# A change to a kernel

A Trainium2 kernel in raw Bass. Each change is traced through the code before it is run; then its result is given, and at the end why.

## The inputs

From the reference program:

~~~python
D_MODEL = 1024
BATCH = 1
SEQ = 1024
DEPTH = 1
LRU_WIDTH = 5 * D_MODEL // 4
LRU_BLOCKS = 16
LRU_BLOCK = LRU_WIDTH // LRU_BLOCKS
CONV_WIDTH = 4
LRU_C = 8.0
RW_HEAD = 64
RW_WIDTH = D_MODEL
RW_HEADS = RW_WIDTH // RW_HEAD
RW_DECAY_LORA = 64
RW_AAA_LORA = 64
RW_MV_LORA = 32
RW_GATE_LORA = 160
RW_LN_EPS = 64e-5
ATT_HEAD = 64
ATT_HEADS = D_MODEL // ATT_HEAD
ATT_KV_HEADS = ATT_HEADS // 4
ATT_GROUP = ATT_HEADS // ATT_KV_HEADS
ATT_WIDTH = ATT_HEADS * ATT_HEAD
KV_WIDTH = ATT_KV_HEADS * ATT_HEAD
WINDOW = 128
BLOCK = 128
D_FF = -(-8 * D_MODEL // (3 * 256)) * 256
N_BRANCH = 3
RMS_EPS = 1e-6
QK_EPS = 1e-6
NEG_INF = -1e30
RW_SIZES = (RW_WIDTH, RW_WIDTH, RW_WIDTH, RW_DECAY_LORA, RW_AAA_LORA, RW_GATE_LORA)
RW_COLS = sum(RW_SIZES)
RW_POINTS = tuple(int(v) for v in np.cumsum(RW_SIZES)[:-1])
IN_SIZES = (LRU_WIDTH, LRU_WIDTH, RW_COLS, ATT_WIDTH, KV_WIDTH, KV_WIDTH, N_BRANCH * D_MODEL)
IN_COLS = sum(IN_SIZES)
~~~

The reference program's inputs, by name, type and shape:

~~~text
x: float32 [1, 1024, 1024]
c: float32 [1, 1024]
w_ada: float32 [1, 1024, 6144]
b_ada: float32 [1, 6144]
w_in: float32 [1, 1024, 10528]
conv_w: float32 [1, 4, 1280]
conv_b: float32 [1, 1280]
lru_wa: float32 [1, 16, 80, 80]
lru_ba: float32 [1, 1280]
lru_wx: float32 [1, 16, 80, 80]
lru_bx: float32 [1, 1280]
lru_lambda: float32 [1, 1280]
w_lru_o: float32 [1, 1280, 1024]
rw_mu: float32 [1, 3360]
rw_w0: float32 [1, 1024]
rw_w2: float32 [1, 64, 1024]
rw_a0: float32 [1, 1024]
rw_a2: float32 [1, 64, 1024]
rw_g2: float32 [1, 160, 1024]
rw_kk: float32 [1, 1024]
rw_ka: float32 [1, 1024]
rw_rk: float32 [1, 1024]
rw_ln_w: float32 [1, 1024]
rw_ln_b: float32 [1, 1024]
rw_v0: float32 [0, 1024]
rw_v1: float32 [0, 1024, 32]
rw_v2: float32 [0, 32, 1024]
w_rw_o: float32 [1, 1024, 1024]
q_gain: float32 [1, 64]
k_gain: float32 [1, 64]
sinks: float32 [1, 16]
w_att_o: float32 [1, 1024, 1024]
w_out: float32 [1, 1024, 1024]
w_ffn_in: float32 [1, 1024, 5632]
w_ffn_out: float32 [1, 2816, 1024]
~~~

## The kernel

This version passes the check below. Parts that the changes do not touch are left out, as marked.

~~~python
import math
from contextlib import ExitStack
import numpy as np
import concourse.bass as bass
from concourse import mybir
F32 = mybir.dt.float32
F32R = mybir.dt.float32r
I32 = mybir.dt.int32
ALU = mybir.AluOpType
ACT = mybir.ActivationFunctionType
AX = mybir.AxisListType
P = 128
T = 1024
# ... lines 14 to 17 left out
LRU_G = 5
# ... lines 19 to 23 left out
CHUNK = 64
CHUNKS = T // CHUNK
LEVELS = int(math.log2(CHUNK))
# ... lines 27 to 41 left out
C_ID, C_BD, C_ONE, C_ATT, C_AM, C_E2, C_RST, C_LV = 0, 128, 256, 384, 896, 1024, 1088, 2112
C_N = C_LV + 2 * LEVELS * CHUNK
# ... lines 44 to 91 left out
        self.before = i * PER[name] + at
        self.loads = i * (PER[name] // 2) + at // 2 - STREAM_START // 2
def build(nc, a, out):
    ctx = ExitStack()
    with ctx:
        def sb(name, shape, dt=F32):
            return ctx.enter_context(nc.sbuf_tensor(name, shape, dt))
        def sem(name):
            return ctx.enter_context(nc.semaphore(name))
        def dram(name, rows):
            return nc.dram_tensor(name, (rows, T), F32, kind="Internal").ap()
        y_a, y_b, y_c, gates = dram("y_a", LRU_W), dram("y_b", RW_W), dram("y_c", D), dram("gates_sig", 3 * D)
        x_hi = sb("x_hi", [P, KT, T], F32R)
        x_lo = sb("x_lo", [P, KT, T], F32R)
# ... lines 106 to 119 stand in the diff
        headsum = keep[:, C_BD:C_BD + P]
        ones = keep[:, C_ONE:C_ONE + P]
        def carve(sizes):
            at, got = 0, {}
            for name, n in sizes:
                got[name] = arena[:, at:at + n]
                at += n
            assert at <= ARENA, at
            return got
# ... lines 129 to 136 left out
        s_wsplit = sem("weights_split")
# ... lines 138 to 142 left out
        def made_by(engine, *names):
            got = [sem(n) for n in names]
            engine_sems[engine] += got
            return got if len(got) > 1 else got[0]
# ... lines 147 to 159 left out
                  "PE": sem("pe_waits_passed")}
        def wait_alone(eng):
            eng.sem_inc(passed[eng.engine.name], 1)
        def upto(n):
            return max(n, 0) + 1 if isinstance(n, int) else n + 1
# ... lines 165 to 167 left out
        def load_block(sp, blk, src, width):
            n = src.shape[1] * width
            dst = w_raw[:, blk.slot, 0:n].rearrange("p (k m) -> p k m", m=width)
            sp.wait_ge(s_wsplit, upto(blk.before - 1))
            wait_alone(sp)
            sp.dma_start(dst, src).then_inc(s_w[blk.slot], 16)
        def split_block(pool, blk, n):
# ... lines 175 to 180 left out
            nc.gpsimd.tensor_tensor(lo, raw, hi.bitcast(F32), ALU.subtract).then_inc(s_wsplit, 1)
        def three_passes(dst, w, x, first, last):
            (wh, wl), (xh, xl) = w, x
            n = len(dst)
            for m, (wp, xp) in enumerate(((wh, xh), (wh, xl), (wl, xh))):
                for h in range(n):
                    ins = nc.tensor.matmul(dst[h], wp, xp[h], start=first and m == 0, stop=last and m == 2)
            return ins
        def dense(pe, blk, width=P, tiles=KT, first=0, ready=None, after=None, used=None):
            pe.wait_ge(s_wsplit, upto(blk.before + 1))
            dst = [ps[0:width, 2 * blk.slot + h, :] for h in range(2)]
# ... lines 192 to 221 left out
        def load_parameters(act):
            for src, dst in (("rw_w0", PR_W0), ("rw_a0", PR_A0), ("rw_kk", PR_KK), ("rw_ka", PR_KA), ("rw_rk", PR_RK),
                             ("rw_ln_w", PR_LNW), ("rw_ln_b", PR_LNB)):
                act.dma_start(row_rw[dst:dst + 8, :], a[src][0].rearrange("(t p) -> t p", p=P)).then_inc(s_par, 16)
# ... lines 226 to 229 left out
            for src, dst in (("conv_b", LP_CB), ("lru_ba", LP_BA), ("lru_bx", LP_BX), ("lru_lambda", LP_LAM)):
                act.dma_start(row_lru[dst:dst + LRU_T, :], a[src][0].rearrange("(t p) -> t p", p=P)).then_inc(s_par, 16)
            act.dma_start(sinks_b, a["sinks"].broadcast_to([P, 16])).then_inc(s_par, 16)
        gain_sem = sem("gains_loaded")
        def load_gains(sp):
            for col, name in ((0, "q_gain"), (1, "k_gain")):
# ... lines 236 to 243 stand in the diff
        al, rt = rw["ar"][:, 0:T], rw["ar"][:, T:2 * T]
        chunked = lambda ap: ap.rearrange("p (c n) -> p c n", c=CHUNKS)
        ar = rw["ar"].rearrange("p (s c n) -> p c s n", s=2, c=CHUNKS)
        scratch = arena[:, rw_at["t1"]:rw_at["t1"] + 4 * T]
        tk = scratch.rearrange("p (c q n) -> p c q n", c=CHUNKS, q=4)
        TK_V, TK_B, TK_K, TK_A = range(4)
        am = rw["am"].rearrange("p (c q n) -> p c q n", c=CHUNKS, q=4)
        AM_BA, AM_BR, AM_KA, AM_KR = range(4)
        xx = rw["xx"].rearrange("p (o c n) -> p o c n", o=2, c=CHUNKS)
        y1 = chunked(rw["y1"])
        gt, qq, ffm, SS = chunked(rt), chunked(rw["bn"]), chunked(rw["kt"]), chunked(al)
        HEADS = (slice(0, 64), slice(64, 128))
        def batch(B):
            return slice(B * BATCH, (B + 1) * BATCH)
        def blocks_of(ap, lv, odd):
# ... lines 259 to 269 stand in the diff
        (r_tk, r_am, r_x0, r_y1, r_xu, r_ak, r_w, r_qmg, r_s, r_y) = made_by(
            "pe", "tokens_major_done", "pair_products_done", "level0_product_done", "level_product_done", "level_update_done", "ak_v_done",
            "solve_done", "q_m_and_g_done", "state_done", "y_batch_done")
        (a_xp, a_sa, a_sqk, a_gate, a_g, a_exp, a_f, a_wa) = made_by(
            "act", "rw_stream_copied", "rw_sigmoids_ready", "rw_kk_squared", "gate_ready", "rw_g_ready",
            "rw_exponentials", "rw_state_scale", "rw_lora_in_ready")
# ... lines 276 to 282 stand in the diff
        lr = carve([("xp", T + 8), ("xa", LRU_G * T), ("ga", T), ("gx", T), ("aa", T), ("a2", T), ("gy", T), ("ya", T),
                    ("gw", LRU_G * 4 * P), ("ada", 2 * 1024), ("acc", 1024), ("halo", 2 * T)])
        LRU_ARENA = 14 * T + 8 + 20 * P + 2048 + 1024
        halo = lr["halo"].rearrange("p (s n) -> p s n", s=2)
        HALO_DONE = (1, 3, 5, 7, 8)
        l_halo = made_by("act", "lru_halo_ready")
# ... lines 289 to 298 left out
        l_ev, l_sa, l_rt, l_exp = made_by("act", "lru_block_evacuated", "lru_gates_ready", "lru_root_ready", "lru_decay_ready")
        l_pe, l_ada = made_by("pe", "lru_gates_done", "ada_sums_taken")
# ... lines 301 to 394 left out
        def _(sp):
# ... lines 396 to 401 left out
            for part, (n0, n1) in enumerate(ADA_PARTS):
                for n in range(n0, n1):
# ... lines 404 to 406 left out
                    sp.dma_start(ada_w0[:, n % ADA_SLOTS, :], src).then_inc(s_ada[part], 16)
# ... lines 408 to 410 left out
            sp.dma_start(rw["am"][:, 0:C_N - C_AM], a["consts"][:, C_AM:C_N]).then_inc(s_mask, 16)
            w2, a2, g2 = a["rw_w2"][0], a["rw_a2"][0], a["rw_g2"][0]
            with sp.Fori(0, PAIRS) as i:
                for c in range(3):
                    load_block(sp, Block("rwkv", c, i), cols(w_in, COL_RW + c * RW_W + i * P, P), P)
                sp.wait_ge(r_g, upto(i))
                wait_alone(sp)
# ... lines 418 to 424 stand in the diff
                for nm, q in (("lru_wa", 0), ("lru_wx", 1)):
                    for b, side, r0, r1, br, o0, o1, bo in PIECES_OF[j]:
                        src = a[nm][0, bass.ds(g * 8 + b, 1), br:br + r1 - r0, bo:bo + o1 - o0].rearrange("o n m -> (o n) m")
                        sp.dma_start(gw[r0:r1, j, q, abs(side), o0:o1], src).then_inc(s_gw[j], 16)
            with sp.Fori(0, TURNS["lru"]) as g:
                for c, (kind, j) in enumerate(LRU_ORDER):
# ... lines 431 to 447 left out
            for gg in range(GROUPS):
                b = Block("att", 3 * gg)
                dst = w_raw[:, b.slot, :].rearrange("p (k s m) -> p k s m", k=KT, s=2)
                sp.wait_ge(s_wsplit, upto(b.before - 1))
                for s in range(2):
                    src = cols(w_in, COL_K + 256 * s + HEAD * gg, HEAD)
                    sp.dma_start(dst[:, :, s, :], src).then_inc(s_w[b.slot] if s else s_kfirst, 16)
# ... lines 455 to 494 left out
            def load_down(blk, turn, part):
                rows = wo[bass.ds(turn * (2 * P), 2 * P), part * 512:(part + 1) * 512].rearrange("(k p) m -> p k m", p=P)
# ... lines 497 to 499 left out
            with sp.Fori(0, TURNS["ffn"]) as i:
                for part in range(2):
                    sp.wait_ge(m_ss, upto(3 + part))
# ... lines 503 to 507 left out
            for part in range(2):
                load_up(Block("ffn_last", part), 2 * TURNS["ffn"] + 1, part)
            for part in range(2):
                load_down(Block("ffn_last", 2 + part), TURNS["ffn"], part)
# ... lines 512 to 516 left out
        def _(pool):
            seed(pool, "pool")
            def split_turns(name, sizes):
                with pool.Fori(0, TURNS[name]) as i:
                    for c, n in enumerate(sizes):
                        split_block(pool, Block(name, c, i), n)
            for c, n in enumerate((1024, 1024, 256)):
                split_block(pool, Block("lora", c), n)
# ... lines 525 to 532 stand in the diff
            split_turns("lru", [1024] * (2 * LRU_G))
            for c in range(PER["att"]):
                if c % 3 == 0:
                    pool.wait_ge(s_kfirst, (c // 3 + 1) * 16)
# ... lines 537 to 547 left out
        def _(pe):
            mm = nc.tensor.matmul
# ... lines 550 to 575 left out
            for k in range(KT):
# ... lines 577 to 580 left out
                for blk in lora:
                    w = [t[:, blk.slot, k * P:(k + 1) * P] for t in (w_hi, w_lo)]
                    x = [[t[:, k, h * 512:(h + 1) * 512] for h in range(2)] for t in (x_hi, x_lo)]
                    ins = three_passes([ps[:, 2 * blk.slot + h, :] for h in range(2)], w, x, k == 0, k == KT - 1)
# ... lines 585 to 587 left out
            dense(pe, Block("lora", 2), width=32)
            pe.wait_ge(a_xp, upto(2))
            def sums(dst_bank, lhs, x):
                for h in range(2):
                    ins = mm(ps[:, dst_bank + h, :], lhs, x[:, h * 512:(h + 1) * 512], start=True, stop=True)
                return ins
# ... lines 594 to 600 stand in the diff
                    mm(ps[:, 4 + h, :], rw["lw"][0:64, :], rw["wa"][0:64, hs], start=True, stop=True)
                    ins = mm(ps[:, 6 + h, :], rw["lw"][64:128, :], rw["wa"][64:128, hs], start=True, stop=True)
                ins.then_inc(r_lwa, 1)
                pe.wait_ge(a_gate, upto(i * 3))
# ... lines 605 to 607 left out
                def key_squares(k):
# ... lines 609 to 612 left out
                    if k < 4:
                        for c in range(CHUNKS // 4 * k, CHUNKS // 4 * (k + 1)):
                            for hp in HEADS:
                                ins = mm(ps[hp, 4, c:c + 1], rw["bv"][hp, c * CHUNK:(c + 1) * CHUNK], ones[hp, 0:1], start=True, stop=True)
                        if k == 3:
                            ins.then_inc(r_kks, 1)
# ... lines 619 to 626 stand in the diff
                dense(pe, Block("rwkv", 3, i), after=key_squares)
                pe.wait_ge(a_xp, upto(XP0 + i * 3 + 3))
                dense(pe, Block("rwkv", 4, i))
                pe.wait_ge(v_kn, upto(i * 2 + 1))
# ... lines 631 to 635 left out
                each = [[(c, h, hp) for c in range(B * BATCH, (B + 1) * BATCH) for h, hp in enumerate(HEADS)] for B in range(2)]
                for B in range(2):
# ... lines 638 to 640 left out
                    for j in range(4 * B, 4 * B + 4):
                        tok = slice(j * P, (j + 1) * P)
                        for q, src in enumerate((rw["v"], rw["bn"], rw["kt"], al)):
                            ins = pe.transpose(ps[:, j, q * P:(q + 1) * P], src[:, tok], ident)
                    ins.then_inc(r_tk, 1)
                for quarter in range(4):
# ... lines 647 to 649 left out
                    for c in range(4 * quarter, 4 * quarter + 4):
                        for src, at in ((rw["bn"], 0), (rw["kt"], 2 * CHUNK)):
                            for hp in HEADS:
                                dst = ps[hp, c // 2, c % 2 * 256 + at:c % 2 * 256 + at + 2 * CHUNK]
# ... lines 654 to 691 left out
                for B in range(2):
                    pe.wait_ge(v_xu, upto(xu_count(i, LEVELS - 1, B, 1)))
# ... lines 694 to 750 left out
            def lru_gates(g, j):
# ... lines 752 to 758 left out
                rows = slice(0 if j + 1 < LRU_G else 64, P if j > 0 else 64)
                for q in range(2):
                    for h in range(2):
                        hs = slice(h * 512, (h + 1) * 512)
# ... lines 763 to 980 left out
            def down(name, c0, i, turn):
                pe.wait_ge(m_hl, upto(turn * 2 + 2))
                for m in range(8):
# ... lines 984 to 990 left out
                    dst = [ps[:, 4 + 2 * (m % 2) + h, :] for h in range(2)]
# ... lines 992 to 1036 left out
        def _(act):
# ... lines 1038 to 1055 left out
            for t in range(8):
                fn(xs[:, t, :], xs[:, t, :], ACT.Copy, scale=rstd[:, t:t + 1]).then_inc(p0_act, 1)
            act.wait_ge(lam_s, upto(2))
            fn(rate2, rate, ACT.Exp, scale=-1.0).then_inc(p0_act, 1)
            for k in range(KT):
                act.wait_ge(h_tmp, upto(k + 1))
                fn(x_hi[:, k, :], h_tmpb[:, k % 2, :], ACT.Copy).then_inc(h_hi, 1)
            xp = rw["xp"]
            def copy_stream(blk, count, mixed, width=P):
                act.wait_ge(s_dense, upto(blk.before + 1))
                act.wait_ge(v_mix, upto(mixed))
                fn(halves(xp[0:width, 1:T + 1]), ps[0:width, 2 * blk.slot:2 * blk.slot + 2, :], ACT.Copy).then_inc(a_xp, 1)
            act.wait_ge(h_lo, upto(KT))
            for c, width in enumerate((P, P, 32)):
                copy_stream(Block("lora", c), c, 2 * c, width)
# ... lines 1071 to 1079 stand in the diff
                    copy_stream(Block("rwkv", s, i), None, XM0 + i * 6 + 2 * s)
                def gate(c):
                    blk = Block("rwkv", 3 + c, i)
                    act.wait_ge(s_dense, upto(blk.before + 1))
                    act.wait_ge(s_gst, upto(i * 48 + c * 16))
                    fn(halves(rw["gs"]), pair_of(blk.slot), ACT.Sigmoid).then_inc(a_gate, 1)
                    act.wait_ge(a_gate, upto(i * 3 + c + 1))
                    act.dma_start(gates[bass.ds(c * D + i * P, P), :], rw["gs"]).then_inc(s_gst, 16)
# ... lines 1088 to 1093 stand in the diff
                act.wait_ge(v_c, upto(i * VC + PREP.index("before") + 1))
                fn(rw["sig"], rw["sig"], ACT.Exp, scale=-DECAY).then_inc(a_exp, 1)
                act.wait_ge(s_yb, upto(i * 16))
                fn(rw["t2"], rw["L"], ACT.Exp, scale=-DECAY).then_inc(a_exp, 1)
                act.wait_ge(a_exp, upto(i * 3 + 2))
                fn(rw["L"], rw["L"], ACT.Exp, scale=DECAY).then_inc(a_exp, 1)
                stream(1)
                act.wait_ge(v_c, upto(i * VC + PREP.index("kk") + 1))
                fn(rw["bv"], rw["t1"], ACT.Square).then_inc(a_sqk, 1)
                stream(2)
                act.wait_ge(r_g, upto(i + 1))
                fn(halves(rw["g"]), ps[:, 6:8, :], ACT.Copy).then_inc(a_g, 1)
                gate(0)
                gate(1)
                for B in range(2):
                    act.wait_ge(r_tk, upto(i * 2 + B + 1))
                    for b0 in (4 * B, 4 * B + 2):
                        for h, hp in enumerate(HEADS):
                            src = ps[0:64, b0:b0 + 2, :].rearrange("p j (q h n) -> p j q h n", q=4, h=2)[:, :, :, h, :]
                            fn(tk[hp, 2 * b0:2 * b0 + 4:2, :, :], src, ACT.Copy).then_inc(a_tk, 1)
                for B in range(2):
                    act.wait_ge(r_ak, upto(i * 2 + B + 1))
                    fn(am[:, batch(B), AM_KA, :], bank(B, 1), ACT.Copy).then_inc(a_ak, 1)
                for lv in range(1, LEVELS):
                    for B in range(2):
                        act.wait_ge(r_y1, upto(y1_count(i, lv, B)))
                        fn(blocks_of(y1[:, batch(B), :], lv, 0), blocks_of(bank(B, 2), lv, 0), ACT.Copy).then_inc(a_y1, 1)
                act.wait_ge(v_post, upto(i * POST + 2))
                fn(rw["t1"], rw["A"], ACT.Square).then_inc(a_ysq, 1)
# ... lines 1123 to 1126 left out
                for h, hp in enumerate(HEADS):
                    src = ps[0:64, 4:6, :].rearrange("p b (j h n) -> p (b j) h n", j=4, h=2)[:, :, h, :]
                    fn(rw["t2"][hp, :].rearrange("p (j c n) -> p j c n", j=8, c=2)[:, :, 0, :], src, ACT.Copy).then_inc(a_yt, 1)
                act.wait_ge(v_post, upto(i * POST + POST))
                act.dma_start(y_b[bass.ds(i * P, P), :], rw["t2"]).then_inc(s_yb, 16)
# ... lines 1132 to 1135 left out
            for g in range(TURNS["lru"]):
                for c, (kind, j) in enumerate(LRU_ORDER):
                    blk = Block("lru", c, g)
                    lp = lambda row: lru_par[:, bass.ds(g * LRU_G + (row + j), 1)]
                    if kind == "x":
# ... lines 1141 to 1143 left out
                        fn(halves(lr["xp"][:, 3:T + 3]), pair_of(blk.slot), ACT.Copy).then_inc(l_ev, 1)
# ... lines 1145 to 1147 left out
                    if j + 1 < LRU_G:
                        fn(halo[0:64, j % 2, :], xa_t[0:64, j + 1, :], ACT.Copy).then_inc(l_halo, 1)
                    if j > 0:
                        fn(halo[64:128, j % 2, :], xa_t[64:128, j - 1, :], ACT.Copy).then_inc(l_halo, 1)
# ... lines 1152 to 1157 left out
                    fn(halves(lr["ga"]), ps[:, 4:6, :], ACT.Sigmoid, bias=lp(LP_BA)).then_inc(l_sa, 1)
                    fn(halves(lr["gx"]), ps[:, 6:8, :], ACT.Sigmoid, bias=lp(LP_BX)).then_inc(l_sa, 1)
                    act.wait_ge(l_sa, upto(g * (2 * LRU_G) + (2 * j + 2)))
                    fn(lr["a2"], lr["ga"], ACT.Exp, scale=rate2[:, bass.ds(g * LRU_G + j, 1)]).then_inc(l_exp, 1)
                    fn(lr["aa"], lr["ga"], ACT.Exp, scale=rate[:, bass.ds(g * LRU_G + j, 1)]).then_inc(l_exp, 1)
                    act.wait_ge(l_sq, upto(g * LRU_G + (j + 1)))
                    fn(lr["a2"], lr["a2"], ACT.Sqrt, scale=-1.0, bias=one_b).then_inc(l_rt, 1)
            def copy_half(gg, c, h):
# ... lines 1166 to 1176 left out
                fn(tile[:, h * 512:(h + 1) * 512], ps[:, BANK_D + h, :], ACT.Copy).then_inc(t_cp, 1)
            def copy_part(m, h):
# ... lines 1179 to 1184 left out
                fn(p0[:, m, h * 512:(h + 1) * 512], ps[:, BANK_D + h, :], ACT.Copy).then_inc(t_cp, 1)
# ... lines 1186 to 1189 left out
            def kv_tokens(gg, hb):
# ... lines 1191 to 1193 left out
                fn(akv[:, gg % 3, 1 + 4 * hb:5 + 4 * hb, :], ps[:, BANK_X, :].rearrange("p (b d) -> p b d", b=4), ACT.Copy).then_inc(t_v, 1)
# ... lines 1195 to 1197 left out
            def k_scaled(gg, hb):
# ... lines 1199 to 1201 left out
                fn(ak[:, gg % 2, P + hb * 512:P + (hb + 1) * 512], ps[:, BANK_X, :], ACT.Copy, scale=at_["gk"]).then_inc(t_k2, 1)
# ... lines 1203 to 1215 left out
            def probs_copy(U):
                act.wait_ge(t_pt, upto(U + 1))
                act.wait_ge(t_o, upto(U - 1))
                fn(halves(apt[:, U % 2, :]), ps[:, BANK_P:BANK_P + 2, :], ACT.Copy).then_inc(t_ptc, 1)
            def out_copy(U):
# ... lines 1221 to 1224 left out
                fn(ayc[:, t, n0 * P:(n0 + 2) * P], ps[:, BANK_O, 0:256], ACT.Copy).then_inc(t_oc, 1)
# ... lines 1226 to 1228 left out
            def high_y(g, k):
# ... lines 1230 to 1232 left out
                fn(x_hi[:, HALF * (g % 2) + k, :], yraw[n % Y_SLOTS], ACT.Copy).then_inc(m_hi, 1)
# ... lines 1234 to 1278 left out
            def x_channels(t):
                act.wait_ge(m_ev, upto(EV0[BR[FIRST_WITH_X][0]]))
                act.wait_ge(m_pe, upto(t + 1))
                fn(x2[:, :, t * P:(t + 1) * P], ps[:, 4 + 2 * (t % 2):6 + 2 * (t % 2), :].rearrange("p b (k n) -> p (b k) n", n=P), ACT.Copy).then_inc(m_xt, 1)
            def high_mix(m):
                act.wait_ge(m_ev, upto(EV0["ob1"] + M_EV["ob1"] * (m + 1)))
                fn(x_hi[:, (HALF * (len(BR) % 2) + m) % KT, :], mix[:, m, :], ACT.Copy).then_inc(m_hi, 1)
# ... lines 1286 to 1308 left out
            def high_unscaled(k):
                fn(x_hi[:, (HALF + k) % KT, :], x2[:, k, :], ACT.Copy, scale=mod[:, MOD_SC2 + k:MOD_SC2 + k + 1]).then_inc(m_hi, 1)
# ... lines 1311 to 1326 left out
            fn(halves(factor), ps[:, 6:8, :], ACT.Copy).then_inc(m_rt, 1)
# ... lines 1328 to 1341 left out
            def hidden_high(tile, t):
                act.wait_ge(m_act, upto(tile + 1))
                fn(hid_hi[:, t, :], mt[:, t, :], ACT.Copy).then_inc(m_hh, 1)
# ... lines 1345 to 1353 left out
            for m in range(8):
                act.wait_ge(m_op, upto(m + 1))
                fn(mix[:, :, m * P:(m + 1) * P], ps[:, LAST_BANK[m]:LAST_BANK[m] + 2, :].rearrange("p b (t n) -> p (b t) n", n=P), ACT.Copy).then_inc(m_o, 1)
        @blockctx.vector
        def _(dve):
# ... lines 1359 to 1380 left out
            for part, (n0, n1) in enumerate(ADA_PARTS):
                for n in range(n0, n1):
                    c_k, acc = mod[:, 48 + n // 2:49 + n // 2], ada_acc0[:, n % 2, :]
                    if n == n0:
                        dve.wait_ge(s_ada[part], 16 * (n1 - n0))
# ... lines 1386 to 1394 left out
            def ada_add(part):
                c0, c1 = ADA_COLS[part]
                dve.wait_ge(ada_pe, upto(part + 1))
                v.tensor_tensor(mod[:, c0:c1], ps[:, part, c0:c1], mod[:, c0:c1], ALU.add).then_inc(ada_out, 1)
# ... lines 1399 to 1401 left out
            def modulate(k):
# ... lines 1403 to 1405 left out
                v.tensor_scalar(halves(h_tmpb[:, k % 2, :]), pair_of(2 + k % 2), mod[:, MOD_SC1 + k:MOD_SC1 + k + 1], mod[:, MOD_SH1 + k:MOD_SH1 + k + 1],
                                ALU.mult, ALU.add).then_inc(h_tmp, 1)
            modulate(0)
            ada_add(2)
            for k in range(KT):
# ... lines 1411 to 1415 left out
                v.tensor_tensor(x_lo[:, k, :], h_tmpb[:, k % 2, :], x_hi[:, k, :].bitcast(F32), ALU.subtract).then_inc(h_lo, 1)
            dve.wait_ge(h_lo, upto(KT))
            v.memset(rw["xp"][:, 0:1], 0.0).then_inc(v_zero, 1)
            dve.wait_ge(v_zero, upto(1))
            def level_mask(lv, o):
                m = lv_mask[:, (2 * lv + o) * CHUNK:(2 * lv + o + 1) * CHUNK].bitcast(I32).unsqueeze(1).broadcast_to([P, BATCH, CHUNK])
                return blocks_of(m, lv, o)
            xp = rw["xp"]
            def mix_stream(copied, mixed, dst, mu, width=P):
                dve.wait_ge(a_xp, upto(copied))
                x0, x1 = xp[0:width, 0:T], xp[0:width, 1:T + 1]
                v.tensor_tensor(dst, x0, x1, ALU.subtract).then_inc(v_mix, 1)
# ... lines 1428 to 1442 stand in the diff
            dve.wait_ge(p0_act, upto(19))
            step(v.tensor_scalar(z, e, 2.0, None, ALU.add))
            step(v.reciprocal(z, z))
            step(v.tensor_tensor(z, z, e, ALU.mult))
            step(v.tensor_tensor(z2, z, z, ALU.mult))
            step(v.tensor_scalar(acc, z2, 2.0 / 19, 2.0 / 17, ALU.mult, ALU.add))
            for m in (15, 13, 11, 9, 7, 5, 3, 1):
                step(v.tensor_tensor(acc, acc, z2, ALU.mult))
                step(v.tensor_scalar(acc, acc, 2.0 / m, None, ALU.add))
            step(v.tensor_tensor(acc, acc, z, ALU.mult))
            step(v.tensor_scalar(z, lam, -1.0, 0.0, ALU.mult, ALU.max))
            step(v.tensor_tensor(acc, acc, z, ALU.add))
            step(v.tensor_scalar(rate, acc, -8.0, None, ALU.mult))
            step(v.tensor_scalar(rate2, acc, -16.0, None, ALU.mult))
            for k, val in enumerate((64e-5, 1.0)):
                step(v.memset(bias_t[:, k + 1:k + 2], val))
            assert steps[0] == 9 + SOFT - 1, steps[0]
            with dve.Fori(0, PAIRS) as i:
                par = lambda c: rw_par[:, bass.ds(i + c, 1)]
                count = [0]
                def prep(name, ins, wait=True):
                    assert PREP[count[0]] == name
                    count[0] += 1
                    ins.then_inc(v_c, 1)
                    if wait:
                        dve.wait_ge(v_c, upto(i * VC + count[0]))
                def mixed(s, dst):
                    mix_stream(XP0 + i * 3 + s + 1, XM0 + i * 6 + 2 * s, dst, par(PR_MU + 8 * s))
# ... lines 1471 to 1477 stand in the diff
                prep("df", v.tensor_tensor(df.unsqueeze(2), Lc[:, :, CHUNK - 1:CHUNK], mid.unsqueeze(2), ALU.subtract))
                prep("ff", v.tensor_tensor(df[:, 0:CHUNKS - 1], df[:, 0:CHUNKS - 1], mid[:, 1:CHUNKS], ALU.add))
                prep("Lc", v.tensor_tensor(Lc, Lc, mid.unsqueeze(2).broadcast_to([P, CHUNKS, CHUNK]), ALU.subtract))
                prep("before", v.tensor_tensor(sig, L, sig, ALU.subtract))
                mixed(1, kt)
                prep("kk", v.tensor_scalar(t1, kt, par(PR_KK), None, ALU.mult))
                dve.wait_ge(a_sa, upto(i * 2 + 2))
                prep("gain", v.tensor_scalar(bn, A, -1.0, par(PR_KA), ALU.add, ALU.mult))
                prep("k", v.scalar_tensor_tensor(kt, bn, 1.0, kt, ALU.add, ALU.mult))
                prep("b", v.scalar_tensor_tensor(bn, t1, -1.0, A, ALU.mult, ALU.mult))
                prep("rk", v.scalar_tensor_tensor(rw["y1"], rt, par(PR_RK), kt, ALU.mult, ALU.mult))
                dve.wait_ge(a_exp, upto(i * 3 + 1))
                prep("al", v.tensor_tensor(al, t1, sig, ALU.mult), wait=False)
                dve.wait_ge(a_exp, upto(i * 3 + 2))
                prep("rt", v.tensor_tensor(rt, rt, t2, ALU.mult), wait=False)
                dve.wait_ge(a_exp, upto(i * 3 + 3))
                prep("bt", v.tensor_tensor(bn, bn, L, ALU.mult), wait=False)
                prep("kt", v.tensor_tensor(kt, kt, L, ALU.mult), wait=False)
# ... lines 1496 to 1513 left out
                for k in range(4):
                    dve.wait_ge(r_am, upto(i * 4 + k + 1))
                    v.tensor_tensor(rw["am"][:, k * T:(k + 1) * T].rearrange("p (c n) -> p c n", n=2 * CHUNK),
                                    ps[:, 2 * k:2 * k + 2, :].rearrange("p b (c n) -> p (b c) n", n=2 * CHUNK),
                                    am_mask.unsqueeze(1).broadcast_to([P, 8, 2 * CHUNK]), ALU.mult).then_inc(v_am, 1)
                    if k % 2 == 1:
                        B = k // 2
                        part = am[:, batch(B), AM_BA, :]
                        dve.wait_ge(v_am, upto(i * 6 + 3 * B + 2))
                        v.tensor_tensor(part, part, kn_b[:, batch(B), :], ALU.mult).then_inc(v_am, 1)
                dve.wait_ge(x_id, upto(i + 1))
                for B in range(2):
                    dve.wait_ge(v_am, upto(i * 6 + 3 * B + 3))
                    wait_alone(dve)
                    v.copy_predicated(blocks_of(xx[:, 1, batch(B), :], 0, 1), level_mask(0, 1), blocks_of(am[:, batch(B), AM_BA, :], 0, 1)).then_inc(v_x0, 1)
# ... lines 1529 to 1539 left out
                for B in range(2):
                    for n, dst in enumerate((tk[:, batch(B), TK_A, :], am[:, batch(B), AM_KA, :])):
                        dve.wait_ge(r_w, upto(i * 4 + 2 * B + n + 1))
                        v.tensor_tensor(dst, bank(B, 3 - n), kn_b[:, batch(B), :], ALU.mult).then_inc(v_w, 1)
                for B in range(2):
                    dve.wait_ge(r_qmg, upto(i * 6 + 3 * B + 1))
                    v.tensor_tensor(qq[:, batch(B), :], bank(B, 1), eye.unsqueeze(1).broadcast_to([P, BATCH, CHUNK]), ALU.add).then_inc(v_qmg, 1)
                    dve.wait_ge(r_qmg, upto(i * 6 + 3 * B + 2))
                    v.tensor_tensor(ffm[:, batch(B), :], bank(B, 2), rw["ff"][:, batch(B)].unsqueeze(2).broadcast_to([P, BATCH, CHUNK]), ALU.mult).then_inc(v_qmg, 1)
                    dve.wait_ge(r_qmg, upto(i * 6 + 3 * B + 3))
                    v.tensor_tensor(gt[:, batch(B), :], bank(B, 0), gt[:, batch(B), :], ALU.add).then_inc(v_qmg, 1)
                for B in range(2):
                    dve.wait_ge(v_qmg, upto(i * 6 + 3 * B + 2))
                    for c in range(max(1, B * BATCH), min((B + 1) * BATCH, CHUNKS - 1)):
                        dve.wait_ge(r_s, upto(i * STEPS + c))
                        v.scalar_tensor_tensor(SS[:, c + 1, :], bank(B, 3)[:, c % BATCH, :], rw["ff"][:, c:c + 1], ffm[:, c, :], ALU.mult, ALU.add).then_inc(v_s, 1)
# ... lines 1556 to 1580 left out
            v.memset(lr["xp"][:, 0:3], 0.0).then_inc(l_z, 1)
            v.memset(lr["gw"], 0.0).then_inc(gw_zero, 1)
            xpv, gx, a2, aa, ya, gy = (lr[k] for k in ("xp", "gx", "a2", "aa", "ya", "gy"))
            def conv(g, j):
# ... lines 1585 to 1588 left out
                v.tensor_scalar(xa, xpv[:, 3:3 + T], lp(LP_CW + 3 * LRU_T), lp(LP_CB), ALU.mult, ALU.add).then_inc(l_cv, 1)
                for q in range(3):
                    dve.wait_ge(l_cv, upto(g * (4 * LRU_G) + (4 * j + q + 1)))
                    v.scalar_tensor_tensor(xa, xpv[:, q:q + T], lp(LP_CW + q * LRU_T), xa, ALU.mult, ALU.add).then_inc(l_cv, 1)
# ... lines 1593 to 1604 left out
            def later_ada_add(g, u):
                dve.wait_ge(l_ada, upto(g * ADA_U + (u + 1)))
                cols8 = mod[:, bass.ds(g * (8 * ADA_U) + (16 + 8 * u), 8)]
                v.tensor_tensor(cols8, ps[:, ADA_BANK[u], 0:8], cols8, ALU.add).then_inc(ada_out, 1)
# ... lines 1609 to 1617 left out
            def recur(g, j):
                dve.wait_ge(l_u, upto(g * (3 * LRU_G) + (3 * j + 2)))
                dve.wait_ge(l_exp, upto(g * (2 * LRU_G) + (2 * j + 2)))
                v.tensor_tensor_scan(gx, aa, gx, 0.0, ALU.mult, ALU.add).then_inc(l_u, 1)
# ... lines 1622 to 1654 left out
            def k_sums(gg):
# ... lines 1656 to 1661 left out
                v.tensor_reduce(at_["kss"], kk3, AX.X, ALU.add).then_inc(t_n, 1)
# ... lines 1663 to 1673 left out
            def peaks(U):
# ... lines 1675 to 1683 left out
                v.tensor_tensor(sc, ps[:, BANK_S:BANK_S + 2, :].rearrange("p h (n k) -> p h n k", n=2), mask, ALU.add).then_inc(t_d, 1)
# ... lines 1685 to 1692 left out
                v.tensor_tensor(sm[:, SM_SINK, :, :], by_sink(sinks_b, gg, t), neg, ALU.add).then_inc(t_d, 1)
            def divide(U):
                sm, sc = asm[:, U % 4, :, :, :], asc[:, U % 3, :, :, :]
                dve.wait_ge(t_e, upto(U * 5 + 5))
                v.tensor_tensor(sm[:, SM_DEN, :, :], sm[:, SM_SUM, :, :], sm[:, SM_SINK, :, :], ALU.add).then_inc(t_dc, 1)
# ... lines 1698 to 1701 left out
            def low_y(g, k):
                at = HALF * (g % 2) + k
                dve.wait_ge(m_hi, upto(Y0[g] + k + 1))
                v.tensor_tensor(x_lo[:, at, :], yraw[(Y0[g] + k) % Y_SLOTS], x_hi[:, at, :].bitcast(F32), ALU.subtract).then_inc(m_lo, 1)
# ... lines 1706 to 1724 left out
            v.tensor_scalar(mod[:, MOD_SC2:MOD_SC2 + 8], mod[:, MOD_SC2:MOD_SC2 + 8], 1.0, None, ALU.add).then_inc(ada_fix, 1)
# ... lines 1726 to 1728 left out
            def low_mix(m):
                at = (HALF * (len(BR) % 2) + m) % KT
                dve.wait_ge(m_hi, upto(NY + m + 1))
                v.tensor_tensor(x_lo[:, at, :], mix[:, m, :], x_hi[:, at, :].bitcast(F32), ALU.subtract).then_inc(m_lo, 1)
            for g, (nm, kts, _, _, _, gi) in enumerate(BR):
                for m in range(8):
# ... lines 1735 to 1748 left out
                    elif gi is None:
                        if m == 0:
                            dve.wait_ge(t_cp, upto(6 * GROUPS + 2 * EARLY))
                        v.tensor_tensor(halves(partial), pair_of(blk.slot), halves(p0[:, m, :] if m < EARLY else partial), ALU.add).then_inc(m_ev, 1)
                    elif g == FIRST_GATED:
                        v.tensor_tensor(halves(t), pair_of(blk.slot), halves(partial), ALU.add).then_inc(m_ev, 1)
# ... lines 1755 to 1757 left out
                    else:
# ... lines 1759 to 1761 left out
                        v.tensor_tensor(acc, acc, t, ALU.add).then_inc(m_ev, 1)
            def residual(half, m):
# ... lines 1764 to 1766 left out
                v.scalar_tensor_tensor(r, pair_of(blk.slot), mod[:, MOD_G1 + m:MOD_G1 + m + 1], r, ALU.mult, ALU.add).then_inc(m_res, 1)
# ... lines 1768 to 1774 left out
            def low_unscaled(k):
                dve.wait_ge(m_hi, upto(NY + KT + k + 1))
                at = (HALF + k) % KT
                v.scalar_tensor_tensor(x_lo[:, at, :], x2[:, k, :], mod[:, MOD_SC2 + k:MOD_SC2 + k + 1], x_hi[:, at, :].bitcast(F32), ALU.mult, ALU.subtract).then_inc(m_lo, 1)
            def add_square(k):
                dve.wait_ge(m_sq, upto(k + 1))
                dve.wait_ge(m_n, upto(k - 1))
                v.tensor_tensor(x2_acc, x2_acc, mt[:, k % 2, :], ALU.add).then_inc(m_n, 1)
# ... lines 1783 to 1806 left out
            def first_product():
# ... lines 1808 to 1814 left out
                v.scalar_tensor_tensor(mt[:, 0, :], gtl[:, 1, :], sh_col[:, 1:2], gtl[:, 0, :], ALU.add, ALU.mult).then_inc(m_act, 1)
            dve.wait_ge(m_rt, upto(2))
            normed(0)
            for k in range(KT):
# ... lines 1819 to 1823 left out
                v.scalar_tensor_tensor(x_lo[:, (HALF + k) % KT, :], mt[:, k % 2, :], mod[:, MOD_SH2 + k:MOD_SH2 + k + 1], x_hi[:, (HALF + k) % KT, :].bitcast(F32), ALU.add, ALU.subtract).then_inc(m_nh, 1)
# ... lines 1825 to 1833 left out
            def hidden_low(tile, t):
                dve.wait_ge(m_act, upto(tile + 1))
                dve.wait_ge(m_hh, upto(tile + 1))
                v.tensor_tensor(hid_lo[:, t, :], mt[:, t, :], hid_hi[:, t, :].bitcast(F32), ALU.subtract).then_inc(m_hl, 1)
            def add_down(name, c0, i, turn):
                for m in range(8):
# ... lines 1840 to 1847 left out
                    v.scalar_tensor_tensor(r, ps[:, at:at + 2, :], mod[:, MOD_G2 + m:MOD_G2 + m + 1], r, ALU.mult, ALU.add).then_inc(m_dn, 1)
# ... lines 1849 to 1875 left out
~~~

## The check

Each version is built for the chip and then run in the instruction-level simulator with its race detector on. The run must end, and the outputs must be finite and agree with the reference within bounds. A version can fail by a data race, a semaphore race, a deadlock, NaN or inf, wrong values, a read of memory that it has not written, or a refusal by the build. The simulator fills memory that was never written with NaN and refuses most reads of bytes that still belong to an earlier tile.

## Change 1, to the kernel above

~~~diff
--- before.py
+++ after.py
@@ -106,14 +106,15 @@
         w_raw = sb("w_raw", [P, 2, 1024])
         w_hi = sb("w_hi", [P, 2, 1024], F32R)
         w_lo = sb("w_lo", [P, 2, 1024], F32R)
-        hid_hi = sb("hid_hi", [P, 2, T], F32R)
-        hid_lo = sb("hid_lo", [P, 2, T], F32R)
+        hid = sb("hid", [P, 4 * T], F32R)
+        hid_hi, hid_lo = (hid[:, k * 2 * T:(k + 1) * 2 * T].rearrange("p (a n) -> p a n", a=2) for k in range(2))
+        gate_w = sb("gate_w", [P, 3 * P], F32R)
         keep = sb("keep", [P, C_KEEP])
         rw_par = sb("rw_par", [P, P])
         lru_par = sb("lru_par", [P, P])
         mod = sb("mod", [P, 56])
         small = sb("small", [P, 96])
-        ARENA = 25472
+        ARENA = 25344
         arena = sb("arena", [P, ARENA])
         ps = ctx.enter_context(nc.psum_tensor("ps", [P, 8, 512], F32))
         ident = keep[:, C_ID:C_ID + P]
@@ -236,8 +237,8 @@
                 for h in range(2):
                     sp.dma_start(gains[64 * h:64 * h + 64, col:col + 1], a[name].rearrange("a (n o) -> n (a o)", o=1)).then_inc(gain_sem, 16)
         BATCH = CHUNKS // 2
-        rw_at = {"t1": 5 * T + 8}
-        rw = carve([("wa", T), ("g0", T), ("g1", T), ("xp", T + 8), ("A", T), ("t1", T), ("t2", T), ("sig", T), ("L", T),
+        rw_at = {"t1": 4 * T + 8}
+        rw = carve([("wa", T), ("rst", T), ("xp", T + 8), ("A", T), ("t1", T), ("t2", T), ("sig", T), ("L", T),
                     ("ar", 2 * T), ("bn", T), ("kt", T), ("v", T), ("bv", T), ("g", T), ("gs", T),
                     ("lw", P), ("lg0", P), ("lg1", P), ("df", 2 * CHUNKS), ("ff", CHUNKS), ("kn", CHUNKS), ("ym", CHUNKS), ("yv", CHUNKS),
                     ("am", 4 * T), ("xx", 2 * T), ("y1", T)])
@@ -259,11 +260,13 @@
             return ap.rearrange("p c (b two e) -> p c b two e", two=2, e=2 ** lv)[..., odd, :]
         def bank(B, n, rows=slice(0, P)):
             return ps[rows, 4 * B + (n + 2) % 4, :].rearrange("p (c n) -> p c n", n=CHUNK)
-        masks = hid_hi[:, :, :].rearrange("p a n -> p (a n)")
+        masks, g0_hi, g0_lo, g1_s = (hid[:, k * T:(k + 1) * T] for k in range(4))
         am_mask = masks[:, 0:2 * CHUNK].bitcast(F32)
         eye = masks[:, 2 * CHUNK:3 * CHUNK].bitcast(F32)
-        reset = masks[:, 3 * CHUNK:3 * CHUNK + T].bitcast(F32)
-        lv_mask = hid_lo[:, :, :].rearrange("p a n -> p (a n)")[:, 0:2 * LEVELS * CHUNK]
+        lv_mask = masks[:, 3 * CHUNK:3 * CHUNK + C_N - C_LV]
+        lg0_hi, lg0_lo, lg1_s = (gate_w[:, k * P:(k + 1) * P] for k in range(3))
+        THIRDS = [slice(32 * k, 32 * k + 32) for k in range(3)]
+        G1_ROWS = slice(0, 96)
         s_mask, s_lw = sem("masks_loaded"), sem("lora_weights_loaded")
         mask_ready = made_by("dve", "masks_ready")
         (r_lwa, r_kks, r_g, r_bon, r_yt) = made_by("pe", "rw_lora_done", "rw_kk_sums", "rw_g_done", "rw_bonus_sums", "rw_y_transposed")
@@ -276,7 +279,7 @@
         (a_tk, a_y1, a_ak, a_yt, a_ysq, a_yr) = made_by(
             "act", "tokens_major_first_half", "level_product_ready", "ak_v_ready", "y_first_chunks",
             "y_squared", "y_root")
-        x_id = made_by("pool", "inverse_started")
+        x_id, l_split = made_by("pool", "inverse_started", "lora_gate_weights_split")
         (v_mix, v_kn, v_c, v_fin, v_tk, v_am, v_x0, v_xu, v_w, v_qmg, v_s, v_post, v_zero) = made_by(
             "dve", "rw_stream_mixed", "rw_kk_scale_ready", "rw_prep", "rw_bonus_ready", "tokens_major_second_half", "pair_products_ready", "level0_ready",
             "level_ready", "solve_ready", "q_m_and_g_ready", "state_ready", "rw_post", "rw_zeroed")
@@ -418,7 +421,8 @@
                 sp.dma_start(rw["lw"][0:64, :], w2[:, bass.ds(i * P, P)]).then_inc(s_lw, 16)
                 sp.dma_start(rw["lw"][64:128, :], a2[:, bass.ds(i * P, P)]).then_inc(s_lw, 16)
                 sp.dma_start(rw["lg0"], g2[0:P, bass.ds(i * P, P)]).then_inc(s_lw, 16)
-                sp.dma_start(rw["lg1"][0:32, :], g2[P:160, bass.ds(i * P, P)]).then_inc(s_lw, 16)
+                for rows in THIRDS:
+                    sp.dma_start(rw["lg1"][rows, :], g2[P:160, bass.ds(i * P, P)]).then_inc(s_lw, 16)
                 for c in range(3):
                     load_block(sp, Block("rwkv", 3 + c, i), cols(w_in, COL_G + c * D + i * P, P), P)
             def load_gate_weights(g, j):
@@ -525,8 +529,19 @@
             with pool.Fori(0, PAIRS) as i:
                 for c in range(6):
                     split_block(pool, Block("rwkv", c, i), 1024)
+                    if c == 2:
+                        pool.wait_ge(s_lw, i * 96 + 96)
+                        pool.wait_ge(r_g, upto(i))
+                        wait_alone(pool)
+                        nc.gpsimd.tensor_copy(lg0_hi, rw["lg0"]).then_inc(l_split, 1)
+                        nc.gpsimd.tensor_copy(lg1_s[G1_ROWS, :], rw["lg1"][G1_ROWS, :]).then_inc(l_split, 1)
+                        pool.wait_ge(l_split, upto(i * 4 + 2))
+                        wait_alone(pool)
+                        nc.gpsimd.tensor_tensor(lg0_lo, rw["lg0"], lg0_hi.bitcast(F32), ALU.subtract).then_inc(l_split, 1)
+                        low = THIRDS[2]
+                        nc.gpsimd.tensor_tensor(lg1_s[low, :], rw["lg1"][low, :], lg1_s[low, :].bitcast(F32), ALU.subtract).then_inc(l_split, 1)
                     if c == 1:
-                        pool.wait_ge(mask_ready, upto(2))
+                        pool.wait_ge(mask_ready, upto(3))
                         pool.wait_ge(r_w, upto(i * 4))
                         wait_alone(pool)
                         nc.gpsimd.tensor_copy(rw["xx"].rearrange("p (c n) -> p c n", n=CHUNK), eye.unsqueeze(1).broadcast_to([P, 2 * CHUNKS, CHUNK])).then_inc(x_id, 1)
@@ -594,7 +609,7 @@
             with pe.Fori(0, PAIRS) as i:
                 dense(pe, Block("rwkv", 0, i))
                 pe.wait_ge(a_wa, upto(3))
-                pe.wait_ge(s_lw, i * 64 + 64)
+                pe.wait_ge(s_lw, i * 96 + 96)
                 pe.wait_ge(v_post, upto(i * POST))
                 for h in range(2):
                     hs = slice(h * 512, (h + 1) * 512)
@@ -619,8 +634,13 @@
                     if k in (4, 5):
                         h = k - 4
                         hs = slice(h * 512, (h + 1) * 512)
-                        mm(ps[:, 6 + h, :], rw["lg0"], rw["g0"][:, hs], start=True, stop=False)
-                        ins = mm(ps[:, 6 + h, :], rw["lg1"][0:32, :], rw["g1"][0:32, hs], start=False, stop=True)
+                        if h == 0:
+                            pe.wait_ge(a_wa, upto(6))
+                            pe.wait_ge(v_zero, upto(4))
+                            pe.wait_ge(l_split, upto(i * 4 + 4))
+                            wait_alone(pe)
+                        three_passes([ps[:, 6 + h, :]], (lg0_hi, lg0_lo), ([g0_hi[:, hs]], [g0_lo[:, hs]]), True, False)
+                        ins = mm(ps[:, 6 + h, :], lg1_s[G1_ROWS, :], g1_s[G1_ROWS, hs], start=False, stop=True)
                         if h == 1:
                             ins.then_inc(r_g, 1)
                 pe.wait_ge(a_xp, upto(XP0 + i * 3 + 2))
@@ -1071,9 +1091,16 @@
                 act.wait_ge(v_mix, upto(2 * c + 2))
                 if c == 0:
                     fn(rw["wa"][0:64, :], rw["wa"][0:64, :], ACT.Tanh).then_inc(a_wa, 1)
+                elif c == 1:
+                    fn(rw["A"], rw["A"], ACT.Sigmoid).then_inc(a_wa, 1)
+                    act.wait_ge(a_wa, upto(2))
+                    fn(g0_hi, rw["A"], ACT.Copy).then_inc(a_wa, 1)
                 else:
-                    t = rw["g0"] if c == 1 else rw["g1"][0:32, :]
+                    t = rw["t1"][THIRDS[0], :]
                     fn(t, t, ACT.Sigmoid).then_inc(a_wa, 1)
+                    act.wait_ge(a_wa, upto(4))
+                    for part in (0, 2):
+                        fn(g1_s[THIRDS[part], :], t, ACT.Copy).then_inc(a_wa, 1)
             with act.Fori(0, PAIRS) as i:
                 par = lambda c: rw_par[:, bass.ds(i + c, 1)]
                 def stream(s):
@@ -1088,6 +1115,7 @@
                 stream(0)
                 act.wait_ge(r_lwa, upto(i + 1))
                 fn(halves(rw["sig"]), ps[:, 4:6, :], ACT.Sigmoid, bias=par(PR_W0)).then_inc(a_sa, 1)
+                act.wait_ge(v_zero, upto(4))
                 fn(halves(rw["A"]), ps[:, 6:8, :], ACT.Sigmoid, bias=par(PR_A0)).then_inc(a_sa, 1)
                 act.wait_ge(v_c, upto(i * VC + PREP.index("ff") + 1))
                 fn(rw["ff"], rw["df"][:, 0:CHUNKS], ACT.Exp, scale=-DECAY).then_inc(a_f, 1)
@@ -1428,15 +1456,20 @@
                 dve.wait_ge(v_mix, upto(mixed + 1))
                 v.scalar_tensor_tensor(dst, dst, mu, x1, ALU.mult, ALU.add).then_inc(v_mix, 1)
                 dve.wait_ge(v_mix, upto(mixed + 2))
-            for c, (dst, width) in enumerate(((rw["wa"], P), (rw["g0"], P), (rw["g1"][0:32, :], 32))):
+            for c, (dst, width) in enumerate(((rw["wa"], P), (rw["A"], P), (rw["t1"][THIRDS[0], :], 32))):
                 mix_stream(c + 1, 2 * c, dst, rw_par[0:width, PR_MU_WA + c:PR_MU_WA + c + 1], width)
                 if c == 1:
                     dve.wait_ge(s_mask, 16)
-                    v.tensor_copy(hid_lo[:, :, :].rearrange("p a n -> p (a n)")[:, 0:2 * LEVELS * CHUNK], rw["am"][:, C_LV - C_AM:C_N - C_AM]).then_inc(mask_ready, 1)
-                    v.tensor_copy(masks[:, 0:C_LV - C_AM], rw["am"][:, 0:C_LV - C_AM]).then_inc(mask_ready, 1)
+                    v.tensor_copy(lv_mask, rw["am"][:, C_LV - C_AM:C_N - C_AM]).then_inc(mask_ready, 1)
+                    v.tensor_copy(masks[:, 0:3 * CHUNK], rw["am"][:, 0:C_RST - C_AM]).then_inc(mask_ready, 1)
+                    v.tensor_copy(rw["rst"], rw["am"][:, C_RST - C_AM:C_LV - C_AM]).then_inc(mask_ready, 1)
                     v.memset(rw["y1"], 0.0).then_inc(v_zero, 1)
-                    dve.wait_ge(mask_ready, upto(2))
+                    dve.wait_ge(mask_ready, upto(3))
                     dve.wait_ge(v_zero, upto(2))
+            dve.wait_ge(a_wa, upto(3))
+            v.tensor_tensor(g0_lo, rw["A"], g0_hi.bitcast(F32), ALU.subtract).then_inc(v_zero, 1)
+            dve.wait_ge(a_wa, upto(6))
+            v.tensor_tensor(g1_s[THIRDS[1], :], rw["t1"][THIRDS[0], :], g1_s[THIRDS[0], :].bitcast(F32), ALU.subtract).then_inc(v_zero, 1)
             e, z = rate2, small[:, 66:66 + LRU_T]
             z2 = lsc[:, 0:LRU_T]
             acc = lsc[:, 16:16 + LRU_T]
@@ -1471,7 +1504,7 @@
                 t1, t2, A, L, sig, bn, kt = (rw[n] for n in ("t1", "t2", "A", "L", "sig", "bn", "kt"))
                 mixed(0, rt)
                 dve.wait_ge(a_sa, upto(i * 2 + 1))
-                prep("L", v.tensor_tensor_scan(L, reset, sig, 0.0, ALU.mult, ALU.add))
+                prep("L", v.tensor_tensor_scan(L, rw["rst"], sig, 0.0, ALU.mult, ALU.add))
                 Lc, df, mid = chunked(L), rw["df"][:, 0:CHUNKS], rw["df"][:, CHUNKS:2 * CHUNKS]
                 m = CHUNK // 2 - 1
                 prep("mid", v.tensor_copy(mid.unsqueeze(2), Lc[:, :, m:m + 1]))
~~~

### Trace

1. Hunks in order.
   - `hid_hi`/`hid_lo` become views of one `hid` [P, 4T]. `gate_w` (384 words) is new. ARENA goes from 25472 to 25344.
   - `rw_at["t1"]` becomes 4T+8. `g0` and `g1` leave the carve and `rst` enters.
   - `masks`, `g0_hi`, `g0_lo`, `g1_s` are quarters of `hid`. `lv_mask` moves inside `masks`. `gate_w` gets three views.
   - A new Pool semaphore `l_split`.
   - SP loads `lg1` three times, into rows 0:32, 32:64 and 64:96.
   - Pool splits the gate weights at c == 2, and waits for 3 on `mask_ready`.
   - PE waits `i * 96 + 96`. The gate product becomes three F32R passes plus one K=96 pass into banks 6 and 7.
   - ACT makes `g0_hi` and parts 0 and 2 of `g1_s`. A `v_zero` wait is added before the write of `A`.
   - DVE mixes into `A` and `t1`, makes three mask copies and forms the two low parts. The scan reads `rw["rst"]`.

2. Carve. `wa` 0, `rst` T, `xp` 2T, `A` 3T+8, `t1` 4T+8, which agrees with `rw_at`. `scratch` is t1, t2, sig, L: four contiguous tiles. The sum is 23T + 8 + 384 + 96 = 24040, below 25344. The LRU carve is 14T+8+2560+2048+1024+... = `LRU_ARENA` 19976, also below. The attention and MLP carves are left out, so their fit in 25344 is not visible.

3. Total space. The visible allocations grow by 384 − 128 = 256 words, 1 KiB. In bytes: x 65536, w 24576, hid 16384, gate_w 1536, keep 3584 if `C_KEEP` is 896, parameters 1024, mod and small 608, arena 101376: 214624. The 208 KiB figure in the Trainium skill's SBUF page is 212992, yet the passing version already sums to 213600 under that same assumed `C_KEEP`. So either the assumption or the usable limit for this build differs. The lines do not decide it; a small risk remains.

4. Masks. 3·64 = 192 words, then `C_N - C_LV` = 2·6·64 = 768, ending at 960 ≤ 1024, clear of `g0_hi`. The sources are `am` offsets 0:192, 192:1216 (`C_RST - C_AM` = 192) and 1216:1984. They match the DMA of 1984 words. The three increments meet `upto(3)` on both Pool and DVE.

5. Does DVE order its own use of A? `mix_stream` writes `A` at c=1 and `v_mix` reaches 4. ACT waits `2 * c + 2` = 4, applies sigmoid (a_wa 2), waits for 2, copies to `g0_hi` (a_wa 3). At c=2, `v_mix` 6, sigmoid gives a_wa 4, two copies give 5 and 6. DVE waits for 3 before `g0_lo` and for 6 before part 1 of `g1_s`. `v_zero` counts: xp memset 1, y1 memset 2, g0_lo 3, g1_s 4. PE waits a_wa 6 and v_zero 4, so all these producers have completed.

6. When is `A` reused? ACT's first loop write of `A` follows `act.wait_ge(v_zero, upto(4))`, after DVE's read. `t1` is next written by DVE's `prep("kk")`, after DVE passed a_wa 6, so ACT's readers are done; its own reader of `t1` is earlier in its queue and has been followed by many waits. Closed.

7. Partition shifts. DVE reads rows 0:32 of both inputs and writes 32:64: both inputs share a quadrant, so the Vector page's hang clause for inputs in different quadrants does not apply. ACT copies 0:32 to 64:96; all starts are quadrant boundaries. The final matmul takes both operands from row 0 with K=96. The Pool subtraction uses rows 64:96 for every operand.

8. Arithmetic. The thirds of `lg1_s` are hi, hi, lo; those of `g1_s` are hi, lo, hi. The product is hi·hi + hi·lo + lo·hi. `three_passes` gives the same for the first 128 rows: start on m == 0 only, stop False because last is False, then `start=False, stop=True`. The two lists have one element and n = 1, so `xp[0]` is valid. Every operand is F32R and written as F32R.

9. Weight counts. Six DMAs per pair make 96: pair 0 reaches 96, pair 3 384, pair 7 768. Pool's four increments give l_split 4 after pair 0, 16 after pair 3 and 32 after pair 7. The subtraction waits for `i * 4 + 2`, so both copies have landed, including the in-place row 64:96 case that crosses no core between instructions without a wait.

10. Can SP overwrite `lg0` while Pool reads? SP waits `r_g` for pair i. PE raises `r_g` only after waiting `l_split` at `i * 4 + 4`, hence after Pool's reads. Can Pool overwrite `lg0_hi` while PE reads? Pool waits `r_g` at `upto(i)`, raised on the last gate matmul of pair i−1; matmuls complete in program order. Both directions close. Next-pair increments of `s_lw` cannot arrive before Pool's wait, by the same chain.

11. Is there a cycle? Pool at c=2 needs `s_lw` and `r_g(i)`. SP has already issued rwkv 0 to 2 and needs `r_g(i)`, from PE's block 3 of pair i−1. That needs Pool's split of pair i−1, earlier in Pool's program. For pair 0 the seed satisfies `upto(0)`. PE reaches `l_split` inside block 3, whose split Pool performs after the gate split. DVE and ACT need nothing from Pool's gate split before the loop. No cycle.

12. What does the shift by T meet at phase borders? `t2`, source of the last `y_b` DMA, now lies at 5T+8, which is `xa` tile 4 of the LRU carve; before it coincided with `ga`. The writer changes from ACT to DVE's `conv`. The passing code must order ACT's first `ga` after that DMA. The conv of tile 4 waits on ACT's evacuation by its data; ACT's guard, in the lines left out before or at gates 0, appears to precede that. The `gs` source moves from 16T+8 to 15T+8, inside `ada`, which it already met partly. The mask DMA target moves to 16872; whether the early arena use reaches there is in lines left out.

13. Weighing. All new counters, rows and offsets that are printed agree. The riskiest new access is PE's K=96 product over `g1_s` and `lg1_s`, closed by a_wa 6, v_zero 4 and `l_split` at `i * 4 + 4`. The remaining doubts are space and the overlaps at the phase borders, neither established by a printed line. The forecast is a pass.

Verdict before the run: it passes the check (chance of passing: 75 in 100).

### Result

The version failed with a data race.

~~~text
PsumBankConflict: PSUM bank conflict (core 0): PE WRITE(ps) and the earlier Activation READ(ps) both use PSUM bank 0, partitions 0-31, and nothing orders them: the earlier instruction is Activation instruction #50 and engine PE is only synchronized with Activation instructions through #49.
Prior Instruction I-9131 : ACT Activation wait:S[rw_stream_mixed]>=5 out=[dt.float32@arena_set+2049:[[25344, 32], [1, 1024]]] in=[dt.float32@ps_set:[[4096, 32], [1, 1024]], 0, 1, 0] func=ActivationFunctionType.Copy  update:S[rw_stream_copied]++1
Current Instruction I-2226 :  PE Matmult wait:S[weights_split]>=R[PE_tmp_2223] out=[dt.float32@ps_set:[[4096, 128], [1, 512]]] in=[dt.float32r@x_hi_set:[[8192, 128], [1, 512]], dt.float32r@w_hi_set:[[2048, 128], [1, 128]]] start_tensor_calc=True stop_tensor_calc=False tile_size=(128, 128) tile_position=(0, 0) 
~~~

## Trying a fix

The earlier side, Activation #50, waits `rw_stream_mixed` >= 5 and copies 32 partitions of bank 0 into `xp`: it is `copy_stream` for `Block("lora", 2)`. The later side is a PE matmul into bank 0, likely of `Block("rwkv", 1, i)`. PE waits for only two `a_xp` copies before the loop, then `a_wa` at `upto(3)`. Before the change ACT's third `a_wa` increment was the sigmoid at c == 2, behind the third copy, so that wait also freed bank 0. Change 1 raises `a_wa` three times by the end of c == 1, so the third is now `g0_hi`'s copy, #49. PE must again wait past #50. Counts 4 to 6 all lie behind it; `upto(6)` is the final count and keeps the old meaning, all of ACT's lora work finished. The other printed `a_wa` waits match their new counts.

~~~diff
--- before.py
+++ after.py
@@ -609,5 +609,5 @@
             with pe.Fori(0, PAIRS) as i:
                 dense(pe, Block("rwkv", 0, i))
-                pe.wait_ge(a_wa, upto(3))
+                pe.wait_ge(a_wa, upto(6))
                 pe.wait_ge(s_lw, i * 96 + 96)
                 pe.wait_ge(v_post, upto(i * POST))
~~~

The sixth increment follows Activation #50 in ACT's queue, so PE's wait puts every later write to bank 0 behind that read. ACT reaches six with DVE's mixes and nothing from the pair loop, and PE already needed six in `key_squares`, so no cycle or new count arises. No space is added. What remains is a hidden fault where moved arena tiles meet the LRU phase, above all `t2` under `xa` tile 4; a pass is likelier. Chance of passing: 83 in 100.

The patched version failed with a data race.

~~~text
RaceCondition: Serialization hazard (Pool instruction with Q7 core 4 reading SBUF partitions 64-79 then Pool instruction with Q7 core 0 reading SBUF partitions 64-79): the earlier instruction is Pool instruction #21 and engine Pool is only synchronized with Pool instructions through #20 when the current instruction issues; two Q7 cores both reading, or both writing, the same 16 SBUF partitions at the same time can corrupt data and hang the Pool engine (seen on trn2 hardware). Make the Pool engine wait for the earlier instruction's completion before it issues the current one.
Earlier instruction:
I-1115 :  PL TensorTensor out=[dt.float32r@gate_w_set+128:[[384, 128], [1, 128]]] in=[dt.float32@arena_set+16520:[[25344, 128], [1, 128]], dt.float32@gate_w_set:[[384, 128], [1, 128]]] op=AluOpType.subtract  update:S[lora_gate_weights_split]++1
Current instruction:
[cut]
~~~

### A second try, on top of the first

The bank conflict is gone; the run shows a second fault of change 1. Pool #21, I-1115, is the `lg0_lo` subtraction over 128 partitions, in which core 4 serves 64-79. The current instruction is cut, but core 0 reading 64-79 fits the next one, over `THIRDS[2]`: cores are counted from the operand's start partition, 64. Pool knows only #20, because its `l_split` wait counted the two copies alone. So the start-64 subtraction must wait for the third increment, `upto(i * 4 + 3)`. The same slip stands behind it: `split_block` for block 3 follows over 128 partitions, core 4 on 64-79 again, with no wait on the fourth increment, so `upto(i * 4 + 4)` is needed there. The two copies start at partition 0 and agree in their cores.

~~~diff
--- before.py
+++ after.py
@@ -540,5 +540,9 @@
                         nc.gpsimd.tensor_tensor(lg0_lo, rw["lg0"], lg0_hi.bitcast(F32), ALU.subtract).then_inc(l_split, 1)
                         low = THIRDS[2]
+                        pool.wait_ge(l_split, upto(i * 4 + 3))
+                        wait_alone(pool)
                         nc.gpsimd.tensor_tensor(lg1_s[low, :], rw["lg1"][low, :], lg1_s[low, :].bitcast(F32), ALU.subtract).then_inc(l_split, 1)
+                        pool.wait_ge(l_split, upto(i * 4 + 4))
+                        wait_alone(pool)
                     if c == 1:
                         pool.wait_ge(mask_ready, upto(3))
~~~

Both waits count increments that Pool has already issued, so they cannot deadlock, and each pair still adds four to `l_split`, leaving PE's `upto(i * 4 + 4)` right. The start-64 subtraction is now fenced on both sides from instructions with the other core mapping. Space is unchanged. The risk left is a later fault that these two hid, likely at the arena's LRU border where `t2` meets `xa` tile 4, or in wrong values; a pass is expected. Chance of passing: 82 in 100.

The patched version passed the check.

The run confirms both repairs together; the patched version was not run on a chip. The patch cures both faults and keeps the change whole. `upto(6)` asks more than the bank needs, since `upto(4)` already lies behind the copy; PE gives up an overlap with ACT's two `g1_s` copies. The Pool cores no longer run ahead across the two new waits. Neither Pool wait was tested alone. The forecasts' fault at the LRU border was a guess at left-out lines and did not show.

## Why change 1 failed

The first rule is the Trainium skill's PSUM page: two engines need an order per bank and quadrant. Before the change, ACT's strict FIFO protected the pair, because the awaited Sigmoid stood behind the third lora copy. By that page an overlap on a chip raises `PSUM_COLLISION` and mostly spoils the read.

The second fault has its own rule. In a Pool compute instruction the Q7 cores are counted from the operand's start partition, and by the skill's GPSIMD page consecutive Pool instructions are no barrier between cores. The kernel before change 1 did not have this start-64 subtraction at all.

The trace in hindsight. No step visited `pe.wait_ge(a_wa, upto(3))`, although it stands as context in the diff's own PE hunk. Step 5 numbered the increments correctly ("copies to `g0_hi` (a_wa 3)", "sigmoid gives a_wa 4") but of the waits on `a_wa` it followed only those that the change added. Step 13 then checked only the new counters, and its claim that the remaining doubts were space and the phase borders was false: both faults lay elsewhere. It was assumed that an old wait keeps its meaning when increments are inserted before its target.

Step 9's phrase about row 64:96, "that crosses no core between instructions without a wait", is wrong. The copy starts at partition 0, so core 4 handles partitions 64 to 79; the subtraction starts at 64, so core 0 handles them. The wait for `i * 4 + 2` orders those two, but leaves out the `lg0_lo` subtraction between them, which the second run caught. Nor did anything printed put the start-64 subtraction before the 128-partition split of block 3. Step 7 noted that every operand uses rows 64:96 and did not ask which cores serve them. The patched version waits on both sides.

To carry over. When a change inserts increments into an existing semaphore's sequence, recount every unchanged wait on it and name the instruction that each now stands for. Include the accesses, such as PSUM reads, that it covered only through the engine's queue order. When a Pool instruction starts at another partition than its neighbours in the queue, map the cores of each. Where different cores touch the same 16 partitions, look for a completion wait between the two, both before it and after it.
